# TensorE schedule of the product units: four units interleaved over the contraction tiles for products with readiness waits, the FFN groups and the PLE stage

A Trainium2 kernel in raw Bass, reviewed for correctness before it was run.

## The reference

~~~python
import jax, jax.numpy as jnp
from jax import lax
import numpy as np
D_MODEL = 1024
BATCH = 1
SEQ = 512
DEPTH = 2
CHUNK = 64
N_A_LAYERS = DEPTH // 2
N_B_LAYERS = DEPTH - N_A_LAYERS
GMLP_BLOCK = 128
GMLP_WIDTH = D_MODEL
GMLP_GROUPS = 8
GMLP_GROUP_DIM = GMLP_WIDTH // GMLP_GROUPS
ATTN_HEADS = 16
HEAD_DIM = D_MODEL // ATTN_HEADS
LEFT_CHUNKS = 8
BAND_CHUNKS = LEFT_CHUNKS + 1
BAND = BAND_CHUNKS * CHUNK
REL_CLIP = 256
FFN_HIDDEN = 4 * D_MODEL
RMS_EPS = 1e-6
LN_EPS = 1e-5
NEG_INF = -1e30
def rms_norm(x, g):
    xf = x.astype(jnp.float32)
    y = xf * lax.rsqrt(jnp.mean(xf * xf, axis=-1, keepdims=True) + RMS_EPS)
    return (y * g.astype(jnp.float32)).astype(x.dtype)
def layer_norm(x, g, b):
    xf = x.astype(jnp.float32)
    mu = jnp.mean(xf, axis=-1, keepdims=True)
    xc = xf - mu
    var = jnp.mean(xc * xc, axis=-1, keepdims=True)
    y = xc * lax.rsqrt(var + LN_EPS) * g.astype(jnp.float32) + b.astype(jnp.float32)
    return y.astype(x.dtype)
def gmlp_spatial_gating(h, w_in, ln_g, ln_b, w_s, b_s, w_out):
    bsz, seq, _ = h.shape
    nblk = seq // GMLP_BLOCK
    uv = jax.nn.gelu(h @ w_in)
    u, v = jnp.split(uv, 2, axis=-1)
    v = layer_norm(v, ln_g, ln_b)
    v = v.reshape(bsz, nblk, GMLP_BLOCK, GMLP_GROUPS, GMLP_GROUP_DIM)
    chunk_id = jnp.arange(GMLP_BLOCK) // CHUNK
    mask = chunk_id[:, None] >= chunk_id[None, :]
    w_masked = jnp.where(mask[None], w_s, jnp.zeros((), w_s.dtype))
    sv = jnp.einsum('gij,bnjgd->bnigd', w_masked, v)
    sv = sv + jnp.transpose(b_s)[None, None, :, :, None]
    gate = sv.reshape(bsz, seq, GMLP_WIDTH)
    return (u * gate) @ w_out
def shared_kv_band(h, kv_norm_g, w_k, w_v):
    bsz, seq, _ = h.shape
    nc = seq // CHUNK
    hn = rms_norm(h, kv_norm_g)
    k = (hn @ w_k).reshape(bsz, nc, CHUNK, ATTN_HEADS, HEAD_DIM)
    v = (hn @ w_v).reshape(bsz, nc, CHUNK, ATTN_HEADS, HEAD_DIM)
    def band(t):
        tp = jnp.pad(t, ((0, 0), (LEFT_CHUNKS, 0), (0, 0), (0, 0), (0, 0)))
        tb = jnp.stack([tp[:, o:o + nc] for o in range(BAND_CHUNKS)], axis=2)
        return tb.reshape(bsz, nc, BAND, ATTN_HEADS, HEAD_DIM)
    key_chunk = jnp.arange(nc)[:, None] + jnp.arange(BAND_CHUNKS)[None, :] - LEFT_CHUNKS
    valid = jnp.repeat(key_chunk >= 0, CHUNK, axis=1)
    return band(k), band(v), valid
def relative_bias(table):
    q_pos = jnp.arange(CHUNK)[:, None] + LEFT_CHUNKS * CHUNK
    k_pos = jnp.arange(BAND)[None, :]
    idx = jnp.clip(q_pos - k_pos, -REL_CLIP, REL_CLIP) + REL_CLIP
    return table[:, idx]
def chunk_band_attention(h, w_q, rel_table, w_o, k_band, v_band, valid):
    bsz, seq, _ = h.shape
    nc = seq // CHUNK
    q = (h @ w_q).reshape(bsz, nc, CHUNK, ATTN_HEADS, HEAD_DIM)
    s = jnp.einsum('bcqhd,bckhd->bchqk', q, k_band).astype(jnp.float32)
    s = s * (HEAD_DIM ** -0.5) + relative_bias(rel_table).astype(jnp.float32)[None, None]
    s = jnp.where(valid[None, :, None, None, :], s, NEG_INF)
    p = jax.nn.softmax(s, axis=-1).astype(h.dtype)
    o = jnp.einsum('bchqk,bckhd->bcqhd', p, v_band).reshape(bsz, seq, D_MODEL)
    return o @ w_o
def sq_relu_mlp(h, w_up, w_down):
    return jnp.square(jax.nn.relu(h @ w_up)) @ w_down
def first_inputs(seed: int = 0) -> dict:
    key = jax.random.key(seed)
    ks = jax.random.split(key, 16)
    nrm = jax.random.normal
    D, W, G, H = D_MODEL, GMLP_WIDTH, GMLP_GROUPS, ATTN_HEADS
    return {
        "x": nrm(ks[0], (BATCH, SEQ, D), jnp.float32),
        "norm_g": 1.0 + 0.1 * nrm(ks[1], (DEPTH, 4, D), jnp.float32),
        "a_w_in": nrm(ks[2], (N_A_LAYERS, D, 2 * W), jnp.float32) * D ** -0.5,
        "a_ln_g": 1.0 + 0.1 * nrm(ks[3], (N_A_LAYERS, W), jnp.float32),
        "a_ln_b": 0.02 * nrm(ks[4], (N_A_LAYERS, W), jnp.float32),
        "a_w_s": nrm(ks[5], (N_A_LAYERS, G, GMLP_BLOCK, GMLP_BLOCK), jnp.float32) * GMLP_BLOCK ** -0.5,
        "a_b_s": 1.0 + 0.1 * nrm(ks[6], (N_A_LAYERS, G, GMLP_BLOCK), jnp.float32),
        "a_w_out": nrm(ks[7], (N_A_LAYERS, W, D), jnp.float32) * W ** -0.5,
        "kv_norm_g": 1.0 + 0.1 * nrm(ks[8], (D,), jnp.float32),
        "w_k": nrm(ks[9], (D, D), jnp.float32) * D ** -0.5,
        "w_v": nrm(ks[10], (D, D), jnp.float32) * D ** -0.5,
        "b_w_q": nrm(ks[11], (N_B_LAYERS, D, D), jnp.float32) * D ** -0.5,
        "b_rel_bias": 0.5 * nrm(ks[12], (N_B_LAYERS, H, 2 * REL_CLIP + 1), jnp.float32),
        "b_w_o": nrm(ks[13], (N_B_LAYERS, D, D), jnp.float32) * D ** -0.5,
        "w_up": nrm(ks[14], (DEPTH, D, FFN_HIDDEN), jnp.float32) * D ** -0.5,
        "w_down": nrm(ks[15], (DEPTH, FFN_HIDDEN, D), jnp.float32) * FFN_HIDDEN ** -0.5,
    }
def first_block(x, norm_g, a_w_in, a_ln_g, a_ln_b, a_w_s, a_b_s, a_w_out,
              kv_norm_g, w_k, w_v, b_w_q, b_rel_bias, b_w_o, w_up, w_down):
    h = x
    k_band = v_band = valid = None
    for layer in range(DEPTH):
        g = norm_g[layer]
        if layer < N_A_LAYERS:
            m = gmlp_spatial_gating(rms_norm(h, g[0]), a_w_in[layer], a_ln_g[layer],
                                    a_ln_b[layer], a_w_s[layer], a_b_s[layer], a_w_out[layer])
        else:
            if layer == N_A_LAYERS:
                k_band, v_band, valid = shared_kv_band(h, kv_norm_g, w_k, w_v)
            j = layer - N_A_LAYERS
            m = chunk_band_attention(rms_norm(h, g[0]), b_w_q[j], b_rel_bias[j], b_w_o[j],
                                     k_band, v_band, valid)
        h = h + rms_norm(m, g[1])
        f = sq_relu_mlp(rms_norm(h, g[2]), w_up[layer], w_down[layer])
        h = h + rms_norm(f, g[3])
    return h
DEPTH_2 = 1
Q_BLOCK = 128
ROPE_THETA = 10000.0
EPS = 1e-6
GN_EPS = 1e-5
NEG_BIG = -1e30
A_HEADS = 8
A_HEAD_DIM = 64
IDX_HEADS = 8
IDX_DIM = 64
TOPK_MAX = 256
A_WIDTH = A_HEADS * A_HEAD_DIM
R_HEADS = 4
R_QK_DIM = 128
R_V_DIM = 256
R_WIDTH = R_HEADS * R_V_DIM
D_FF = 2816
PLE_DIM = 256
IN_SPLITS = (
    A_HEADS * A_HEAD_DIM,
    A_HEAD_DIM,
    A_HEAD_DIM,
    IDX_HEADS * IDX_DIM,
    IDX_DIM,
    IDX_HEADS,
    R_HEADS * R_QK_DIM,
    R_HEADS * R_QK_DIM,
    R_HEADS * R_V_DIM,
    R_HEADS * R_V_DIM,
    D_MODEL,
    D_MODEL,
)
IN_WIDTH = sum(IN_SPLITS)
def rms_norm_2(x, g):
    xf = x.astype(jnp.float32)
    y = xf * lax.rsqrt(jnp.mean(xf * xf, axis=-1, keepdims=True) + EPS)
    return (y * g.astype(jnp.float32)).astype(x.dtype)
def swiglu(x, w_gate, w_up, w_down):
    return (jax.nn.silu(x @ w_gate) * (x @ w_up)) @ w_down
def rope(t, pos):
    half = t.shape[-1] // 2
    inv = ROPE_THETA ** (-jnp.arange(half, dtype=jnp.float32) / half)
    ang = pos.astype(jnp.float32)[..., None] * inv
    cos = jnp.cos(ang)[:, :, None, :]
    sin = jnp.sin(ang)[:, :, None, :]
    t1 = t[..., :half].astype(jnp.float32)
    t2 = t[..., half:].astype(jnp.float32)
    return jnp.concatenate([t1 * cos - t2 * sin, t2 * cos + t1 * sin], axis=-1).astype(t.dtype)
def dsa_attention(q, k, v, q_idx, k_idx, w_idx, n_sel):
    b, s = q.shape[0], q.shape[1]
    nb = s // Q_BLOCK
    key_pos = jnp.arange(s)
    k_idx32 = k_idx.astype(jnp.float32)
    def to_blocks(t):
        return jnp.moveaxis(t.reshape((b, nb, Q_BLOCK) + t.shape[2:]), 1, 0)
    def one_block(args):
        qb, qib, wb, blk = args
        qpos = blk * Q_BLOCK + jnp.arange(Q_BLOCK)
        visible_end = (qpos // CHUNK + 1) * CHUNK
        admissible = key_pos[None, :] < visible_end[:, None]
        rel = jax.nn.relu(jnp.einsum('bqhd,bsd->bqhs', qib.astype(jnp.float32), k_idx32))
        score = jnp.einsum('bqhs,bqh->bqs', rel, wb.astype(jnp.float32))
        score = jnp.where(admissible[None], score, NEG_BIG)
        top_val, top_pos = lax.top_k(score, n_sel)
        valid = top_val > 0.5 * NEG_BIG
        k_sel = jax.vmap(lambda kb, ib: kb[ib])(k, top_pos)
        v_sel = jax.vmap(lambda vb, ib: vb[ib])(v, top_pos)
        logits = jnp.einsum('bqhd,bqkd->bqhk', qb, k_sel).astype(jnp.float32) * (A_HEAD_DIM ** -0.5)
        logits = jnp.where(valid[:, :, None, :], logits, NEG_BIG)
        probs = jax.nn.softmax(logits, axis=-1).astype(v.dtype)
        return jnp.einsum('bqhk,bqkd->bqhd', probs, v_sel)
    out = lax.map(one_block, (to_blocks(q), to_blocks(q_idx), to_blocks(w_idx), jnp.arange(nb)))
    return jnp.moveaxis(out, 0, 1).reshape(b, s, -1)
def retention(q, k, v):
    b, s, h, dk = q.shape
    dv = v.shape[-1]
    n = s // CHUNK
    log_gamma = jnp.log1p(-jnp.exp2(-5.0 - jnp.arange(h, dtype=jnp.float32)))
    idx = jnp.arange(CHUNK, dtype=jnp.float32)
    decay_intra = jnp.exp(log_gamma[:, None, None] * jnp.abs(idx[:, None] - idx[None, :]))
    decay_q = jnp.exp(log_gamma[None, :] * (idx[:, None] + 1.0))
    decay_k = jnp.exp(log_gamma[None, :] * (CHUNK - 1.0 - idx[:, None]))
    decay_chunk = jnp.exp(log_gamma * CHUNK)
    qc = q.reshape(b, n, CHUNK, h, dk)
    kc = (k * (dk ** -0.5)).reshape(b, n, CHUNK, h, dk)
    vc = v.reshape(b, n, CHUNK, h, dv)
    scores = jnp.einsum('bnihd,bnjhd->bnhij', qc, kc) * decay_intra
    y_intra = jnp.einsum('bnhij,bnjhe->bnihe', scores, vc)
    kv = jnp.einsum('bnjhd,bnjhe,jh->nbhde', kc, vc, decay_k)
    def step(state, kv_n):
        return decay_chunk[None, :, None, None] * state + kv_n, state
    _, prev = lax.scan(step, jnp.zeros((b, h, dk, dv), jnp.float32), kv)
    y_cross = jnp.einsum('bnihd,nbhde->bnihe', qc, prev) * decay_q[None, None, :, :, None]
    return (y_intra + y_cross).reshape(b, s, h, dv)
def group_norm_heads(y, g):
    mean = jnp.mean(y, axis=-1, keepdims=True)
    var = jnp.mean(jnp.square(y - mean), axis=-1, keepdims=True)
    yn = (y - mean) * lax.rsqrt(var + GN_EPS)
    return yn.reshape(y.shape[0], y.shape[1], -1) * g.astype(jnp.float32)
def second_inputs(seed: int = 0) -> dict:
    key = jax.random.key(seed)
    ks = jax.random.split(key, 24)
    f32 = jnp.float32
    def w(k, shape, fan_in, scale=1.0):
        return jax.random.normal(k, shape, f32) * (scale * fan_in ** -0.5)
    def gain(k, shape):
        return 1.0 + 0.05 * jax.random.normal(k, shape, f32)
    offsets = jax.random.randint(ks[2], (BATCH, 1), 0, 4096)
    positions = (offsets + jnp.arange(SEQ)[None, :]).astype(jnp.int32)
    return {
        'x': jax.random.normal(ks[0], (BATCH, SEQ, D_MODEL), f32),
        'p': jax.random.normal(ks[1], (DEPTH_2, BATCH, SEQ, PLE_DIM), f32),
        'positions': positions,
        'ffn1_norm': gain(ks[3], (DEPTH_2, D_MODEL)),
        'ffn1_w_gate': w(ks[4], (DEPTH_2, D_MODEL, D_FF), D_MODEL),
        'ffn1_w_up': w(ks[5], (DEPTH_2, D_MODEL, D_FF), D_MODEL),
        'ffn1_w_down': w(ks[6], (DEPTH_2, D_FF, D_MODEL), D_FF, 0.5),
        'mix_norm': gain(ks[7], (DEPTH_2, D_MODEL)),
        'w_in': w(ks[8], (DEPTH_2, D_MODEL, IN_WIDTH), D_MODEL),
        'ret_gn': gain(ks[9], (DEPTH_2, R_WIDTH)),
        'w_branch_a': w(ks[10], (DEPTH_2, A_WIDTH, D_MODEL), A_WIDTH),
        'w_branch_b': w(ks[11], (DEPTH_2, R_WIDTH, D_MODEL), R_WIDTH),
        'w_out': w(ks[12], (DEPTH_2, D_MODEL, D_MODEL), D_MODEL, 0.5),
        'ffn2_norm': gain(ks[13], (DEPTH_2, D_MODEL)),
        'ffn2_w_gate': w(ks[14], (DEPTH_2, D_MODEL, D_FF), D_MODEL),
        'ffn2_w_up': w(ks[15], (DEPTH_2, D_MODEL, D_FF), D_MODEL),
        'ffn2_w_down': w(ks[16], (DEPTH_2, D_FF, D_MODEL), D_FF, 0.5),
        'ple_norm': gain(ks[17], (DEPTH_2, D_MODEL)),
        'w_ple_gate': w(ks[18], (DEPTH_2, D_MODEL, D_MODEL), D_MODEL),
        'w_ple_proj': w(ks[19], (DEPTH_2, PLE_DIM, D_MODEL), PLE_DIM, 0.5),
        'final_norm': gain(ks[20], (D_MODEL,)),
    }
def second_block(x, p, positions, ffn1_norm, ffn1_w_gate, ffn1_w_up, ffn1_w_down,
              mix_norm, w_in, ret_gn, w_branch_a, w_branch_b, w_out,
              ffn2_norm, ffn2_w_gate, ffn2_w_up, ffn2_w_down,
              ple_norm, w_ple_gate, w_ple_proj, final_norm):
    b, s, _ = x.shape
    n_sel = min(TOPK_MAX, s // 4)
    split_points = []
    acc = 0
    for sz in IN_SPLITS[:-1]:
        acc += sz
        split_points.append(acc)
    h = x
    for i in range(DEPTH_2):
        h = h + 0.5 * swiglu(rms_norm_2(h, ffn1_norm[i]), ffn1_w_gate[i], ffn1_w_up[i], ffn1_w_down[i])
        u = rms_norm_2(h, mix_norm[i])
        z = u @ w_in[i]
        (aq, ak, av, iq, ik, iw, rq, rk, rv, rg, ga, gb) = jnp.split(z, split_points, axis=-1)
        aq = rope(aq.reshape(b, s, A_HEADS, A_HEAD_DIM), positions)
        ak = rope(ak[:, :, None, :], positions)[:, :, 0, :]
        iq = rope(iq.reshape(b, s, IDX_HEADS, IDX_DIM), positions) * (IDX_DIM ** -0.5)
        ik = rope(ik[:, :, None, :], positions)[:, :, 0, :]
        iw = iw * (IDX_HEADS ** -0.5)
        y_a = dsa_attention(aq, ak, av, iq, ik, iw, n_sel)
        rq = rope(rq.reshape(b, s, R_HEADS, R_QK_DIM), positions).astype(jnp.float32)
        rk = rope(rk.reshape(b, s, R_HEADS, R_QK_DIM), positions).astype(jnp.float32)
        rv = rv.reshape(b, s, R_HEADS, R_V_DIM).astype(jnp.float32)
        y_r = group_norm_heads(retention(rq, rk, rv), ret_gn[i]).astype(x.dtype) * jax.nn.silu(rg)
        merged = jax.nn.sigmoid(ga) * (y_a @ w_branch_a[i]) + jax.nn.sigmoid(gb) * (y_r @ w_branch_b[i])
        h = h + merged @ w_out[i]
        h = h + 0.5 * swiglu(rms_norm_2(h, ffn2_norm[i]), ffn2_w_gate[i], ffn2_w_up[i], ffn2_w_down[i])
        gate = jax.nn.sigmoid(rms_norm_2(h, ple_norm[i]) @ w_ple_gate[i])
        h = h + gate * (p[i] @ w_ple_proj[i])
    return rms_norm_2(h, final_norm)
def setup_inputs(seed=0):
    out = dict(first_inputs(seed))
    for name, value in second_inputs(seed + 1).items():
        if name != "x":
            out[name + "_2"] = value
    return out
def reference(
    x, norm_g, a_w_in, a_ln_g, a_ln_b, a_w_s, a_b_s, a_w_out, kv_norm_g, w_k, w_v, b_w_q,
    b_rel_bias, b_w_o, w_up, w_down, p_2, positions_2, ffn1_norm_2, ffn1_w_gate_2, ffn1_w_up_2,
    ffn1_w_down_2, mix_norm_2, w_in_2, ret_gn_2, w_branch_a_2, w_branch_b_2, w_out_2,
    ffn2_norm_2, ffn2_w_gate_2, ffn2_w_up_2, ffn2_w_down_2, ple_norm_2, w_ple_gate_2,
    w_ple_proj_2, final_norm_2,
):
    x = first_block(
        x, norm_g, a_w_in, a_ln_g, a_ln_b, a_w_s, a_b_s, a_w_out, kv_norm_g, w_k, w_v, b_w_q,
        b_rel_bias, b_w_o, w_up, w_down,
    )
    return second_block(
        x, p_2, positions_2, ffn1_norm_2, ffn1_w_gate_2, ffn1_w_up_2, ffn1_w_down_2, mix_norm_2,
        w_in_2, ret_gn_2, w_branch_a_2, w_branch_b_2, w_out_2, ffn2_norm_2, ffn2_w_gate_2,
        ffn2_w_up_2, ffn2_w_down_2, ple_norm_2, w_ple_gate_2, w_ple_proj_2, final_norm_2,
    )
_drawn_inputs = setup_inputs
def setup_inputs(seed=0):
    import zlib
    import numpy as np
    out = dict(_drawn_inputs(seed))
    spreads = {}
    factors = {'a_ln_b': 6.324,
     'ffn1_norm_2': 8.0,
     'mix_norm_2': 4.918,
     'ret_gn_2': 8.0,
     'ffn2_norm_2': 8.0,
     'ple_norm_2': 64.0,
     'p_2': 3.166,
     'w_ple_gate_2': 4.689,
     'w_ple_proj_2': 3.167}
    for name, (base, spread) in spreads.items():
        noise = np.random.default_rng([zlib.crc32(name.encode()), seed]).standard_normal(out[name].shape)
        drawn = base * np.exp(spread * noise) if base else spread * noise
        out[name] = __import__('jax').numpy.asarray(drawn.astype(out[name].dtype))
    for name, factor in factors.items():
        out[name] = (out[name] * factor).astype(out[name].dtype)
    return out
~~~

## The kernel before

This version passed the check below.

Parts that the change does not touch are left out, as marked.

~~~python
from contextlib import ExitStack, contextmanager
import concourse.bass as bass
from concourse import mybir
F32 = mybir.dt.float32
F32R = mybir.dt.float32r
I32 = mybir.dt.int32
ALU = mybir.AluOpType
ACT = mybir.ActivationFunctionType
AX = mybir.AxisListType.X
P = 128
SEQ = 512
D = 1024
DT = D // P
TT = SEQ // P
SLOTS = 4
UNIT = DT * P
CH = 64
HD = 64
FFN_A = 4096 // P
FFN_B = 2816 // P
NEG = -1e30
TAKEN = -3e38
TWO_PI = 6.283185307179586
# ... lines 24 to 26 left out
PI_DOWN = 3.1415925
ROUND = 12582912.0
(G_MIX0, G_MIX0_OUT, G_FFN0, G_FFN0_OUT, G_MIX1, G_MIX1_OUT, G_FFN1, G_FFN1_OUT, G_KV,
 G_B_FFN1, G_B_MIX, G_B_FFN2, G_B_PLE, G_B_FINAL, G_RET) = range(15)
C_EPS6, C_EPS5, C_INV64, C_SIGN64, C_INV128, C_SIGN128 = range(6)
def groups_of(tiles):
    return [min(DT, tiles - g) for g in range(0, tiles, DT)]
PRODUCTS = (("gmlp_v", 8), ("gmlp_u", 8), ("gmlp_out", 8), ("ffn_a0", 2 * FFN_A),
# ... lines 35 to 38 left out
FIRST = {name: sum(n for _, n in PRODUCTS[:k]) for k, (name, _) in enumerate(PRODUCTS)}
UNITS = sum(n for _, n in PRODUCTS)
# ... lines 41 to 51 left out
class Count:
    def __init__(self, sem, n=0):
        self.sem, self.n, self.terms = sem, n, []
    def now(self, back=0):
        value = self.n - back
        for i, per in self.terms:
# ... lines 58 to 63 left out
@contextmanager
def loop(eng, times, counts):
    counts = [(c, per) for c, per in counts if per]
    starts = [c.n for c, _ in counts]
# ... lines 68 to 75 left out
def program(nc, xT, weights, gains, cols, lng, lnb, bs, wsT, rel, pos, ident_d, decay, pT, out):
    with ExitStack() as ctx:
        def at(name, kb, shape, dt=F32):
            return nc.alloc_sbuf_tensor_at(name, shape, dt, offset=16512 + int(kb * 1024))
        H = at("H", 0, [P, DT, SEQ])
        M = at("M", 16, [P, DT, SEQ])
        VT = at("VT", 16, [P, TT, D])
        MGL = at("MGL", 16, [P, DT, SEQ], F32R)
        XH = at("XH", 32, [P, DT, SEQ], F32R)
        XL = at("XL", 48, [P, DT, SEQ], F32R)
        BIAS = at("BIAS", 32, [P, 16, SEQ])
        HH = at("HH", 64, [P, DT, SEQ], F32R)
        HL = at("HL", 80, [P, DT, SEQ], F32R)
        LNG = at("LNG", 64, [P, D])
        LNB = at("LNB", 68, [P, D])
        BS = at("BS", 72, [P, DT, P])
        WST = at("WST", 76, [P, DT, P])
        AQIQ = at("AQIQ", 64, [P, 8, SEQ])
        AK = at("AK", 80, [P, SEQ])
        IK = at("IK", 82, [P, SEQ])
        AVW = at("AVW", 84, [P, TT, P])
        SC = at("SC", 86, [P, 1280])
        MK = at("MK", 91, [P, 1280])
        DECAY = at("DECAY", 64, [P, 4, SEQ])
        YN = at("YN", 72, [P, TT, 256])
        RAW = at("RAW", 96, [P, SLOTS, UNIT])
        WH = at("WH", 112, [P, SLOTS, UNIT], F32R)
        WL = at("WL", 128, [P, SLOTS, UNIT], F32R)
        R1 = at("R1", 144, [P, DT, SEQ])
        MGH = at("MGH", 144, [P, DT, SEQ], F32R)
        PTH = at("PTH", 144, [P, 2, SEQ], F32R)
        PTL = at("PTL", 148, [P, 2, SEQ], F32R)
        PRAW = at("PRAW", 152, [P, 2, SEQ])
        R2 = at("R2", 160, [P, DT, SEQ])
        YAH = at("YAH", 160, [P, 4, SEQ], F32R)
        YAL = at("YAL", 168, [P, 4, SEQ], F32R)
        T = at("T", 176, [P, 4, SEQ])
        SS = at("SS", 184, [P, SEQ])
        RI = at("RI", 186, [P, SEQ])
        PB = at("PB", 188, [P, 3, SEQ])
        PTB = at("PTB", 194, [P, 2, SEQ])
        ROT = at("ROT", 188, [P, 4, SEQ])
        VP = at("VP", 198, [P, 2, TT, P])
        KR = at("KR", 198, [P, SEQ])
        POS = at("POS", 200, [P, SEQ], I32)
        IDENT = at("IDENT", 202, [P, P])
        ONES = at("ONES", 202.5, [P, P])
        GAIN = at("GAIN", 203, [P, 15 * DT])
        COL = at("COL", 203.5, [P, 8])
        RT = at("RT", 203.5625, [P, 8])
        NM = at("NM", 203.625, [P, 4])
        SUM = at("SUM", 203.6875, [P, 4])
        REC = at("REC", 203.75, [P, 4])
        TOP = at("TOP", 203.8125, [P, 8])
        BN = at("BN", 204, [P, TT, 2, 6])
        MV = at("MV", 204.25, [P, TT, 2])
        SD = at("SD", 204.3125, [P, 4])
        RSD = at("RSD", 204.375, [P, 4])
        QP, KP = T[:, 0:2, :], T[:, 2:4, :]
        COS64, SIN64, COS128, SIN128 = (ROT[:, n, :] for n in range(4))
        PS = ctx.enter_context(nc.psum_tensor("PS", [P, 8, SEQ], F32))
        def sem(name):
            return ctx.enter_context(nc.semaphore(name))
# ... lines 139 to 179 left out
        def _(sp):
            split = Count(weights_split)
            u = column = 0
            for times, widths in weight_plan():
                per = sum(widths)
                def body(i):
                    c = column
                    for s, w in enumerate(widths):
                        slot = (u + s) % SLOTS
                        sp.wait_ge(weights_split, split.next())
                        src = weights[:, c:c + w] if i is None else weights[:, bass.ds(i * per + c, w)]
                        sp.dma_start(RAW[:, slot, 0:w], src).then_inc(landed[slot], 16)
                        c += w
                if times == 1:
# ... lines 194 to 201 left out
        def _(pool):
# ... lines 203 to 209 left out
            for times, widths in weight_plan():
                def body():
                    for s, w in enumerate(widths):
                        slot = (u + s) % SLOTS
                        pool.wait_ge(landed[slot], land[slot].next(16))
                        pool.wait_ge(units_done, done.next())
                        raw = RAW[:, slot, 0:w]
                        nc.gpsimd.tensor_tensor(WH[:, slot, 0:w], raw, ONES[:, 0:1].to_broadcast([P, w]),
                                                ALU.mult).then_inc(high_split, 1)
                        pool.wait_ge(high_split, high.next())
                        nc.gpsimd.tensor_tensor(WL[:, slot, 0:w], raw, WH[:, slot, 0:w].bitcast(F32),
                                                ALU.subtract).then_inc(weights_split, 1)
                n = len(widths)
                if times == 1:
                    body()
                else:
                    with loop(pool, times, [(done, n), (high, n)] + [(x, 16) for x in land]):
                        body()
                u += times * n
        @block.tensor
        def _(pe):
            pe.sem_inc(units_done, SLOTS)
            split = Count(weights_split, SLOTS)
            bank = Count(evacuated)
            xr, hr = Count(x_ready), Count(h_ready)
            ss = Count(ss_ready)
            st, sr, pr, pt = Count(staged), Count(s_read), Count(p_ready), Count(pt_ready)
            def product(tiles, xh, xl, ready=None):
                slot = split.n % SLOTS
                pe.wait_ge(weights_split, split.next())
                pe.wait_ge(evacuated, bank.next())
                for k in range(tiles):
                    if ready is not None:
                        pe.wait_ge(ready.sem, ready.now(back=tiles - 1 - k))
                    w = slice(k * P, k * P + P)
                    nc.tensor.matmul(PS[:, slot, :], WH[:, slot, w], xh[:, k, :], start=(k == 0), stop=False)
                    nc.tensor.matmul(PS[:, slot, :], WH[:, slot, w], xl[:, k, :], start=False, stop=False)
                    last = nc.tensor.matmul(PS[:, slot, :], WL[:, slot, w], xh[:, k, :],
                                            start=False, stop=(k == tiles - 1))
                last.then_inc(units_done, 1)
            def products(xh, xl, ready=None):
                with loop(pe, 2, [(split, 4), (bank, 4)]):
                    for s in range(4):
                        product(DT, xh, xl, ready if s == 0 else None)
            def products_token_major(ready=None):
                with loop(pe, 2, [(split, 4), (bank, 4)]):
                    first = split.n
                    for q in range(4):
                        slot = split.n % SLOTS
                        pe.wait_ge(weights_split, split.next())
                        if q == 0:
                            pe.wait_ge(evacuated, bank.next(4))
                        for kk in range(2):
                            k = 2 * q + kk
                            if ready is not None:
                                pe.wait_ge(ready.sem, ready.now(back=DT - 1 - k))
                            w = slice(kk * SEQ, kk * SEQ + SEQ)
                            for j in range(TT):
                                tok = slice(j * P, j * P + P)
                                for n, (x, wt) in enumerate(((XH, WH), (XL, WH), (XH, WL))):
                                    last = nc.tensor.matmul(PS[:, (first + j) % SLOTS, :], x[:, k, tok],
                                                            wt[:, slot, w], start=(k == 0 and n == 0),
                                                            stop=(k == DT - 1 and n == 2))
                        last.then_inc(units_done, 1)
            def stat(token_major=False):
                pe.wait_ge(ss_ready, ss.next(DT))
                if token_major:
                    for j in range(TT):
                        nc.tensor.matmul(PS[:, 5, j:j + 1], SS[:, j * P:j * P + P], ONES[:, 0:1],
                                         start=True, stop=True)
                nc.tensor.matmul(PS[:, 4, :], ONES[:], SS[:], start=True, stop=True).then_inc(stat_ready, 1)
            def ffn(tiles, gated):
                sizes = groups_of(tiles)
                ups = 2 if gated else 1
                def group(size):
                    with loop(pe, size * ups // 4, [(split, 4), (bank, 4)]):
                        for s in range(4):
                            product(DT, XH, XL, xr if s == 0 else None)
                    hr.next(size)
                    with loop(pe, 2, [(split, 4), (bank, 4)]):
                        for s in range(4):
                            product(size, HH, HL, hr if s == 0 else None)
                per = 8 * ups + 8
                with loop(pe, len(sizes) - 1, [(split, per), (bank, per), (hr, DT)]):
                    group(DT)
                group(sizes[-1])
            def attention(rounds, k_of, v_of):
                pe.wait_ge(evacuated, bank.now() + SLOTS)
                with loop(pe, rounds, [(st, 2), (sr, 16), (pr, 16), (pt, 16), (hr, 2)]):
                    sr0, pr0, pt0 = sr.n, pr.n, pt.n
                    def scores(n):
                        a, hh, t = n // 8, n // 4 % 2, n % 4
                        if n % 8 == 0:
                            pe.wait_ge(staged, st.next())
                        if n >= 2:
                            sr.n = sr0 + n - 1
                            pe.wait_ge(s_read, sr.now())
                        r = slice(hh * HD, hh * HD + HD)
                        nc.tensor.matmul(PS[:, 4 + n % 2, 0:n_of(t)], QP[r, a, t * P:t * P + P],
                                         k_of(a)[r, 0:n_of(t)], start=True, stop=True).then_inc(s_done, 1)
                    def transposes(n):
                        pr.n = pr0 + n + 1
                        pe.wait_ge(p_ready, pr.now())
                        if n >= 2:
                            pt.n = pt0 + n - 1
                            pe.wait_ge(pt_ready, pt.now())
                        for k in range(n % 4 + 1):
                            last = nc.tensor.transpose(PS[:, 6 + n % 2, k * P:k * P + P],
                                                       PB[:, n % 3, k * P:k * P + P], IDENT[:])
                        last.then_inc(t_done, 1)
                    def values(n):
                        a, hh, t = n // 8, n // 4 % 2, n % 4
                        pt.n = pt0 + n + 1
                        pe.wait_ge(pt_ready, pt.now())
                        if n == 0:
                            pe.wait_ge(h_ready, hr.now())
                        for k in range(t + 1):
                            last = nc.tensor.matmul(PS[hh * HD:hh * HD + HD, a, t * P:t * P + P],
                                                    v_of(a, hh, k), PTB[:, n % 2, k * P:k * P + P],
                                                    start=(k == 0), stop=(k == t))
                        last.then_inc(pv_done, 1)
                    for n in range(19):
                        if n < 16:
# ... lines 333 to 335 left out
                        if n >= 3:
                            values(n - 3)
                    sr.n = sr0 + 16
                    hr.next(2)
            pe.wait_ge(in_const, 48)
            pe.wait_ge(ones_set, 1)
            stat(token_major=True)
            xr.next(DT)
            products_token_major(xr)
            products(XH, XL)
            pe.wait_ge(in_gmlp, 64)
            pe.wait_ge(v_normed, 1)
            for g in range(DT):
                if g >= 4:
                    pe.wait_ge(gate_read, g - 3)
                for n in range(TT):
                    last = nc.tensor.matmul(PS[:, 4 + g % 4, n * P:n * P + P], VT[:, n, g * P:g * P + P],
                                            WST[:, g, :], start=True, stop=True)
                last.then_inc(gate_done, 1)
            xr.next(DT)
            products(XH, XL, xr)
            stat()
            stat()
            xr.next(DT)
            ffn(FFN_A, False)
            stat()
            stat(token_major=True)
            xr.next(DT)
            products_token_major(xr)
            products(XH, XL)
            hr.next(DT)
            products(HH, HL, hr)
            attention(4, lambda a: KP[:, a, :], lambda a, hh, k: VP[:, a, k, hh * HD:hh * HD + HD])
            products(HH, HL, hr)
            stat()
            stat()
            xr.next(DT)
            ffn(FFN_A, False)
            stat()
            stat()
            xr.next(DT)
            ffn(FFN_B, True)
            stat(token_major=True)
            xr.next(DT)
            products(XH, XL, xr)
            for s in range(3):
                product(DT, XH, XL)
            pe.wait_ge(evacuated, bank.now() + SLOTS)
            for j in range(TT):
                last = nc.tensor.transpose(PS[:, 4, j * P:j * P + P], T[:, 0, j * P:j * P + P], IDENT[:])
            last.then_inc(avw_done, 1)
            pe.wait_ge(index_ready, 1)
            for n in range(32):
                t, h = n // 8, n % 8
                if n >= 4:
                    pe.wait_ge(relu_done, n - 3)
                r = slice(h % 2 * HD, h % 2 * HD + HD)
                nc.tensor.matmul(PS[:, 4 + n % 4, 0:n_of(t)], AQIQ[r, 4 + h // 2, t * P:t * P + P],
                                 IK[r, 0:n_of(t)], start=True, stop=True).then_inc(index_done, 1)
            products(XH, XL)
            products_token_major()
            attention(2, lambda a: AK[:, :], lambda a, hh, k: AVW[:, k, 0:HD])
            kr, sp_, ny, cp = Count(ret_k), Count(ret_p), Count(ret_n), Count(ret_c)
            with loop(pe, 4, [(kr, 1), (sp_, 4), (ny, 4)]) as h:
                pe.wait_ge(ret_k, kr.next())
                for k in range(TT):
                    nc.tensor.matmul(PS[:, 4 + k, 0:SEQ - k * P], KR[:, k * P:k * P + P],
                                     R1[:, bass.ds(2 * h, 1), k * P:SEQ], start=True, stop=True).then_inc(ret_s, 1)
                for t in range(TT):
                    pe.wait_ge(ret_p, sp_.next())
                    for k in range(t + 1):
                        last = nc.tensor.matmul(PS[:, t, 0:256], T[:, k, (t - k) * P:(t - k + 1) * P],
                                                VT[:, k, bass.ds(h * 256, 256)], start=(k == 0), stop=(k == t))
                    last.then_inc(ret_y, 1)
                for c in range(2):
                    for t in range(TT):
                        if c == 0:
                            pe.wait_ge(ret_n, ny.next())
                        last = nc.tensor.transpose(PS[:, 4 + c, t * P:t * P + P], YN[:, t, c * P:c * P + P],
                                                   IDENT[:])
                    last.then_inc(ret_t, 1)
            pe.wait_ge(ret_n, 16)
            products(XH, XL)
            pe.wait_ge(h_ready, hr.now())
            hr.next(DT)
            with loop(pe, 8, [(split, 4), (bank, 4)]):
                product(4, YAH, YAL)
                product(DT, XH, XL)
                product(DT, HH, HL, hr)
                product(DT, XH, XL)
            hr.next(DT)
            products(MGH, MGL, hr)
            stat()
            xr.next(DT)
            ffn(FFN_B, True)
            stat()
            xr.next(DT)
            hr.next(2)
            with loop(pe, 4, [(split, 4), (bank, 4)]):
                for s in range(2):
                    product(DT, XH, XL, xr if s == 0 else None)
                    product(2, PTH, PTL, hr)
            stat()
        @block.scalar
        def _(act):
            S = nc.scalar
            ev = Count(evacuated, SLOTS)
            hn, sq, sr = Count(residual), Count(sq_ready), Count(stat_ready)
            ta, me = Count(to_act), Count(act_self)
            td, pv, mx, hr = Count(t_done), Count(pv_done), Count(max_done), Count(h_ready)
            for dst, src, s in ((H, xT, in_x), (IDENT, ident_d, in_const), (GAIN, gains, in_const),
                                (COL, cols, in_const), (LNG, lng, in_gmlp), (LNB, lnb, in_gmlp),
                                (BS, bs, in_gmlp), (WST, wsT, in_gmlp)):
                act.dma_start(dst[:], src).then_inc(s, 16)
            def passed():
                act.sem_inc(act_go, 1)
            def square(src):
                if sq.n >= 2:
                    act.wait_ge(ss_ready, sq.now(back=1))
                S.activation(T[:, sq.n % 2, :], src, ACT.Square).then_inc(sq_ready, 1)
                sq.next()
            def pre_norm(gs, free, ready):
                for t in range(DT):
                    act.wait_ge(ready.sem, ready.next())
                    square(H[:, t, :])
                    if t == 0:
                        act.wait_ge(units_done, free + SLOTS)
                    for g, dst in gs:
                        S.activation(dst[:, t, :], H[:, t, :], ACT.Copy, scale=gain(g, t)).then_inc(xh_ready, 1)
            def branch_squares(first):
                ev.n = SLOTS + first
                for t in range(DT):
                    act.wait_ge(evacuated, ev.next())
                    square(M[:, t, :])
            def stat(token_major=False):
                act.wait_ge(stat_ready, sr.next())
                if token_major:
                    S.activation(RT[:, 0:4], PS[:, 5, 0:4], ACT.Sqrt, bias=col(C_EPS6), scale=1.0 / D)\
                     .then_inc(root_ready, 1)
                S.activation(RI[:], PS[:, 4, :], ACT.Sqrt, bias=col(C_EPS6), scale=1.0 / D).then_inc(root_ready, 1)
            def ffn(first, tiles, gated):
                sizes = groups_of(tiles)
                ev.n = SLOTS + first
# ... lines 479 to 503 left out
            def attention(rounds, stage, oh):
                with loop(act, rounds, [(mx, 16), (td, 16), (pv, 16)]) as i:
                    stage(i)
                    mx0, td0, pv0 = mx.n, td.n, pv.n
                    for n in range(18):
                        if n < 16:
                            t = n % 4
                            mx.n = mx0 + n + 1
                            act.wait_ge(max_done, mx.now())
                            p = PB[:, n % 3, 0:n_of(t)]
                            S.activation(p, p, ACT.Exp, bias=NM[:, t:t + 1],
                                         accum_out=SUM[:, t:t + 1]).then_inc(exp_done, 1)
                        if n >= 2:
                            c = n - 2
                            td.n = td0 + c + 1
                            act.wait_ge(t_done, td.now())
                            if c >= 2:
                                pv.n = pv0 + c - 1
                                act.wait_ge(pv_done, pv.now())
                            S.activation(PTB[:, c % 2, 0:n_of(c % 4)], PS[:, 6 + c % 2, 0:n_of(c % 4)],
                                         ACT.Copy).then_inc(pt_ready, 1)
                        if n in (11, 17):
                            a = (n - 11) // 6
                            pv.n = pv0 + 8 * a + 8
                            act.wait_ge(pv_done, pv.now())
                            passed()
                            S.activation(oh[:, bass.ds(i * 2 + a, 1), :], PS[:, a:a + 1, :], ACT.Copy)\
# ... lines 531 to 533 left out
            for t in range(DT):
                square(H[:, t, :])
                S.activation(XH[:, t, :], H[:, t, :], ACT.Copy, scale=gain(G_MIX0, t)).then_inc(xh_ready, 1)
            stat(token_major=True)
            for j in range(2 * TT):
# ... lines 539 to 546 left out
            for g in range(DT):
                act.wait_ge(to_act, ta.next())
                S.activation(XH[:, g, :], T[:, g % 2, :], ACT.Copy).then_inc(xh_ready, 1)
            branch_squares(FIRST["gmlp_out"])
            stat()
# ... lines 552 to 557 left out
            stat(token_major=True)
            act.wait_ge(units_done, FIRST["att_q"] + SLOTS)
            for h in range(0, 16, 2):
                act.dma_start(BIAS[:, h:h + 2, :], rel[:, h:h + 2, :]).then_inc(in_bias, 16)
# ... lines 562 to 586 left out
            def swap_halves(half):
                for b in range(0, P, half):
                    o = b + half if b // half % 2 == 0 else b - half
                    last = S.activation(T[o:o + half, 1, :], T[b:b + half, 0, :], ACT.Copy)
                last.then_inc(act_out, 1)
            ev.n = SLOTS + FIRST["mix_heads"]
            with loop(act, 2, [(ev, 4)]):
# ... lines 594 to 615 left out
            attention(2, stage_q, YAH)
            act.wait_ge(h_ready, 2 * FFN_A + 2 * DT + FFN_B + 4)
            act.dma_start(DECAY[:], decay).then_inc(in_decay, 16)
            mv, cp = Count(ret_mv), Count(ret_c)
# ... lines 620 to 626 left out
            for f in range(DT):
                act.wait_ge(evacuated, ev.next())
                S.activation(T[:, 1, :], T[:, 0, :], ACT.Silu).then_inc(act_out, 1)
                act.wait_ge(to_act, ta.next())
                S.activation(HH[:, f, :], T[:, 2, :], ACT.Copy).then_inc(act_out, 1)
            with loop(act, 8, [(ev, 4), (ta, 1)]) as f:
                for s in range(2):
# ... lines 634 to 645 left out
            for k in range(2):
                S.activation(PTH[:, k, :], PRAW[:, k, :], ACT.Copy).then_inc(act_out, 1)
            ev.n = SLOTS + FIRST["ple"]
            for t in range(DT):
# ... lines 650 to 660 left out
        def _(dve):
            dve.sem_inc(evacuated, SLOTS)
            V = nc.vector
# ... lines 664 to 673 left out
            def unit():
                slot = done.n % SLOTS
                dve.wait_ge(units_done, done.next())
                return PS[:, slot, :]
            def add_square(first):
                if not first:
                    dve.wait_ge(ss_ready, ss.now())
                slot = sq.n % 2
                dve.wait_ge(sq_ready, sq.next())
                if first:
                    V.tensor_copy(SS[:], T[:, slot, :]).then_inc(ss_ready, 1)
                else:
                    V.tensor_tensor(SS[:], SS[:], T[:, slot, :], ALU.add).then_inc(ss_ready, 1)
                ss.next()
            def pre_tile(t, gs):
                add_square(t == 0)
                for g, dh, dl, ready in gs:
                    dve.wait_ge(xh_ready, xh.next())
                    V.scalar_tensor_tensor(dl[:, t, :], H[:, t, :], gain(g, t), dh[:, t, :].bitcast(F32),
                                           ALU.mult, ALU.subtract).then_inc(ready, 1)
            def rinv(token_major=False):
                if token_major:
                    dve.wait_ge(root_ready, rr.next())
# ... lines 697 to 712 left out
            def branch(added):
                for t in range(DT):
# ... lines 715 to 719 left out
                    add_square(t == 0)
            def ffn(tiles, gated, tail):
                sizes = groups_of(tiles)
                def low(i, n, s, src):
                    dve.wait_ge(act_out, ao.next())
                    f = bass.ds(i * n + s, 1)
                    V.tensor_tensor(HL[:, f, :], T[:, src:src + 1, :], HH[:, f, :].bitcast(F32),
                                    ALU.subtract).then_inc(h_ready, 1)
                def up_plain(n):
                    with loop(dve, n // 4, [(done, 4), (ao, 4)]) as i:
# ... lines 730 to 734 left out
                def up_gated(n):
                    with loop(dve, n // 2, [(done, 4), (ao, 4)]) as i:
                        for s in range(2):
# ... lines 738 to 740 left out
                            V.tensor_tensor(T[:, 3, :], src, RI[:], ALU.mult).then_inc(evacuated, 1)
                            dve.wait_ge(evacuated, done.now())
                            dve.wait_ge(act_out, ao.next())
                            V.tensor_tensor(T[:, 2, :], T[:, 3, :], T[:, 1, :], ALU.mult).then_inc(to_act, 1)
# ... lines 745 to 759 left out
            def half_step(gs):
                for t in range(DT + 1):
                    if t < DT:
                        src = unit()
                        z = T[:, 2 + t % 2, :]
                        V.tensor_tensor(z, src, M[:, t, :], ALU.add).then_inc(evacuated, 1)
                        dve.wait_ge(evacuated, done.now())
                        V.scalar_tensor_tensor(H[:, t, :], z, 0.5, H[:, t, :], ALU.mult, ALU.add)\
                         .then_inc(residual, 1)
                    if t:
                        pre_tile(t - 1, gs)
            def attention(rounds, add, dh, dl):
                with loop(dve, rounds, [(sd, 16), (ex, 16), (td, 16), (oh, 2), (me, 16)]) as i:
                    sd0, td0 = sd.n, td.n
                    for n in range(18):
                        if n < 16:
                            t = n % 4
                            sd.n = sd0 + n + 1
                            dve.wait_ge(s_done, sd.now())
                            if n >= 3:
                                td.n = td0 + n - 2
                                dve.wait_ge(t_done, td.now())
                            add(i, n, PB[:, n % 3, 0:n_of(t)], PS[:, 4 + n % 2, 0:n_of(t)]).then_inc(s_read, 1)
                            dve.wait_ge(s_read, sd.now())
                            V.tensor_reduce(NM[:, t:t + 1], PB[:, n % 3, 0:n_of(t)], axis=AX, op=ALU.max,
                                            negate=True).then_inc(max_done, 1)
                        if 1 <= n < 17:
                            m = n - 1
# ... lines 788 to 790 left out
                            V.tensor_scalar(PB[:, m % 3, 0:n_of(t)], PB[:, m % 3, 0:n_of(t)], REC[:, t:t + 1],
                                            None, ALU.mult).then_inc(p_ready, 1)
                        if n in (12, 17):
                            a = (n - 12) // 5
                            f = bass.ds(i * 2 + a, 1)
                            dve.wait_ge(oh_ready, oh.next())
                            V.tensor_tensor(dl[:, f, :], PS[:, a:a + 1, :], dh[:, f, :].bitcast(F32),
                                            ALU.subtract).then_inc(h_ready, 1)
                    sd.n, td.n = sd0 + 16, td0 + 16
            dve.wait_ge(in_x, 16)
# ... lines 801 to 803 left out
            rinv(token_major=True)
            dve.wait_ge(ri_ready, ri.now())
            for half in range(2):
                first = done.n
                dve.wait_ge(units_done, done.next(4))
                for j in range(TT):
                    if half:
# ... lines 811 to 813 left out
            for j in range(TT):
# ... lines 815 to 817 left out
                last = V.bn_aggr(MV[:, j, :], BN[:, j, :, :])
            last.then_inc(to_act, 1)
            dve.wait_ge(in_gmlp, 64)
            V.memset(WST[CH:P, :, 0:CH], 0.0)
            dve.wait_ge(act_out, ao.next())
            link(V.reciprocal(RSD[:], SD[:]))
            for j in range(TT):
# ... lines 825 to 827 left out
                last = V.tensor_tensor(v, v, LNB[:], ALU.add)
            last.then_inc(v_normed, 1)
            for f in range(DT):
                if f >= 4:
# ... lines 832 to 834 left out
            for g in range(DT + 1):
# ... lines 836 to 843 left out
                if g:
                    dve.wait_ge(xh_ready, xh.next())
                    V.tensor_tensor(XL[:, g - 1, :], T[:, (g - 1) % 2, :], XH[:, g - 1, :].bitcast(F32),
                                    ALU.subtract).then_inc(x_ready, 1)
# ... lines 848 to 855 left out
            def token_major(half, to):
                first = done.n
                dve.wait_ge(units_done, done.next(4))
                for j in range(TT):
                    V.tensor_scalar(VT[:, j, half * SEQ:half * SEQ + SEQ], PS[:, (first + j) % SLOTS, :],
                                    RT[:, 4 + j:5 + j], None, ALU.mult).then_inc(evacuated, 1)
            token_major(0, VT)
            token_major(1, VT)
# ... lines 864 to 894 left out
            for n, (inv, sign) in enumerate(((C_INV64, C_SIGN64), (C_INV128, C_SIGN128))):
# ... lines 896 to 899 left out
                for part in (TWO_PI_1, TWO_PI_2, TWO_PI_3):
                    link(V.scalar_tensor_tensor(a, k, -part, a, ALU.mult, ALU.add))
                V.tensor_scalar(a, a, PI_DOWN, -PI_DOWN, ALU.min, ALU.max).then_inc(to_act, 1)
                dve.wait_ge(act_out, ao.next())
                link(V.tensor_scalar(a, a, TWO_PI / 4, None, ALU.add))
                link(V.tensor_scalar(k, a, PI_DOWN, -TWO_PI, ALU.is_gt, ALU.mult))
                link(V.tensor_tensor(a, a, k, ALU.add))
                V.tensor_scalar(a, a, PI_DOWN, -PI_DOWN, ALU.min, ALU.max).then_inc(to_act, 1)
                sine = ROT[:, 2 * n + 1, :]
                V.tensor_scalar(sine, sine, col(sign), None, ALU.mult)
                dve.wait_ge(act_out, ao.next())
            ffn(FFN_B, True, lambda: half_step(x_parts(G_B_MIX)))
            rinv(token_major=True)
            def rotate(dst, cos, sin, scale, between=None):
                V.tensor_tensor(T[:, 0, :], unit(), RI[:], ALU.mult).then_inc(evacuated, 1)
                dve.wait_ge(evacuated, done.now())
                V.scalar_tensor_tensor(T[:, 2, :], T[:, 0, :], scale, cos, ALU.mult, ALU.mult)
                if between:
# ... lines 918 to 920 left out
                last = V.tensor_tensor(dst, T[:, 2:3, :], T[:, 3:4, :], ALU.add)
                last.then_inc(dve_self, 1)
                me.next()
            with loop(dve, 2, [(done, 4), (ao, 4), (me, 8)]) as i:
# ... lines 925 to 934 left out
            for n in range(32):
# ... lines 936 to 939 left out
                if h == 0:
                    V.tensor_scalar(s, T[:, n % 2, 0:n_of(t)], w, None, ALU.mult).then_inc(index_added, 1)
                else:
                    dve.wait_ge(index_added, n)
# ... lines 944 to 946 left out
            for t in range(TT):
                s = SC[:, off(t):off(t) + n_of(t)]
                link(V.memset(s[0:CH, n_of(t) - CH:n_of(t)], NEG))
                if t:
                    link(V.tensor_copy(MK[:, off(t):off(t) + n_of(t)], s))
            def take(first, rounds):
                for r in range(first, first + rounds):
                    t = 1 + r // 16
# ... lines 955 to 977 left out
            with loop(dve, 4, [(rs, 4), (ry, 4), (rd, 1), (rt, 2), (me, 5)]) as h:
# ... lines 979 to 983 left out
                for t in range(TT):
# ... lines 985 to 987 left out
                    last = V.bn_aggr(MV[:, t, :], BN[:, t, 0, :])
                last.then_inc(ret_mv, 1)
                dve.wait_ge(ret_sd, rd.next())
                link(V.reciprocal(RSD[:], SD[:]))
# ... lines 992 to 998 left out
            for f in range(DT):
# ... lines 1000 to 1004 left out
                V.tensor_tensor(HL[:, f, :], T[:, 2, :], HH[:, f, :].bitcast(F32), ALU.subtract)\
                 .then_inc(h_ready, 1)
            with loop(dve, 8, [(done, 4), (ao, 3), (me, 2)]) as f:
                V.tensor_copy(T[:, 0, :], unit()).then_inc(evacuated, 1)
# ... lines 1009 to 1017 left out
                V.tensor_tensor(MGL[:, bass.ds(f, 1), :], T[:, 3:4, :], MGH[:, bass.ds(f, 1), :].bitcast(F32),
                                ALU.subtract).then_inc(h_ready, 1)
            for t in range(DT + 1):
                if t < DT:
# ... lines 1022 to 1027 left out
            for k in range(2):
                dve.wait_ge(act_out, ao.next())
                V.tensor_tensor(PTL[:, k, :], PRAW[:, k, :], PTH[:, k, :].bitcast(F32), ALU.subtract)\
                 .then_inc(h_ready, 1)
            for t in range(DT):
                V.tensor_tensor(T[:, 2, :], unit(), RI[:], ALU.mult).then_inc(evacuated, 1)
# ... lines 1034 to 1043 left out
INPUTS = ("xT", "weights", "gains", "cols", "lng", "lnb", "bs", "wsT", "rel", "pos", "ident", "decay", "pT")
def lay_out(i):
# ... lines 1046 to 1120 left out
    for half, inv, sign in ((32, C_INV64, C_SIGN64), (64, C_INV128, C_SIGN128)):
        freq = np.power(f32(10000.0), -np.arange(half, dtype=f32) / f32(half))
        cols[:, inv] = np.tile(freq, P // half)
# ... lines 1124 to 1138 left out
def kernel(**inputs):
# ... lines 1140 to 1145 left out
    for name in INPUTS:
        a = np.ascontiguousarray(laid[name])
        arrays["in_" + name] = a
        ap = nc.dram_tensor("in_" + name, a.shape, mybir.dt.from_np(a.dtype), kind="ExternalInput").ap()
        args.append(ap)
    out = nc.dram_tensor("out_0", (P, DT, SEQ), F32, kind="ExternalOutput").ap()
# ... lines 1152 to 1156 left out
~~~

## The change

Where a product's input tiles arrive one at a time, the TensorE program should use each tile for four output units as soon as it arrives, instead of finishing one unit while the others wait. A new helper `together` runs four units with the contraction tile as the outer loop, each unit in its own PSUM bank, and lines shallower units up so that all four finish on the last tile in unit order. `products`, the first up group and every down group of `ffn`, and the first four PLE units use it. Later units read inputs already known to be ready, so their readiness waits are dropped.

~~~diff
--- before.py
+++ after.py
@@ -246,12 +246,38 @@
                     nc.tensor.matmul(PS[:, slot, :], WH[:, slot, w], xl[:, k, :], start=False, stop=False)
                     last = nc.tensor.matmul(PS[:, slot, :], WL[:, slot, w], xh[:, k, :],
                                             start=False, stop=(k == tiles - 1))
                 last.then_inc(units_done, 1)
+            def together(*units):
+                first = split.n
+                deepest = max(tiles for tiles, *_ in units)
+                for k in range(deepest):
+                    for s, (tiles, xh, xl, ready) in enumerate(units):
+                        slot = (first + s) % SLOTS
+                        kk = k - (deepest - tiles)
+                        if k == 0:
+                            pe.wait_ge(weights_split, split.next())
+                            pe.wait_ge(evacuated, bank.next())
+                        if kk < 0:
+                            continue
+                        if s == 0 or kk == 0:
+                            pe.wait_ge(ready.sem, ready.now(back=tiles - 1 - kk))
+                        w = slice(kk * P, kk * P + P)
+                        nc.tensor.matmul(PS[:, slot, :], WH[:, slot, w], xh[:, kk, :], start=(kk == 0), stop=False)
+                        nc.tensor.matmul(PS[:, slot, :], WH[:, slot, w], xl[:, kk, :], start=False, stop=False)
+                        last = nc.tensor.matmul(PS[:, slot, :], WL[:, slot, w], xh[:, kk, :],
+                                                start=False, stop=(kk == tiles - 1))
+                        if kk == tiles - 1:
+                            last.then_inc(units_done, 1)
             def products(xh, xl, ready=None):
-                with loop(pe, 2, [(split, 4), (bank, 4)]):
+                if ready is not None:
+                    together(*[(DT, xh, xl, ready)] * 4)
                     for s in range(4):
-                        product(DT, xh, xl, ready if s == 0 else None)
+                        product(DT, xh, xl)
+                else:
+                    with loop(pe, 2, [(split, 4), (bank, 4)]):
+                        for s in range(4):
+                            product(DT, xh, xl)
             def products_token_major(ready=None):
                 with loop(pe, 2, [(split, 4), (bank, 4)]):
                     first = split.n
                     for q in range(4):
@@ -280,18 +306,21 @@
                 nc.tensor.matmul(PS[:, 4, :], ONES[:], SS[:], start=True, stop=True).then_inc(stat_ready, 1)
             def ffn(tiles, gated):
                 sizes = groups_of(tiles)
                 ups = 2 if gated else 1
-                def group(size):
-                    with loop(pe, size * ups // 4, [(split, 4), (bank, 4)]):
+                def group(size, first=False):
+                    if first:
+                        together(*[(DT, XH, XL, xr)] * 4)
+                    with loop(pe, size * ups // 4 - first, [(split, 4), (bank, 4)]):
                         for s in range(4):
-                            product(DT, XH, XL, xr if s == 0 else None)
+                            product(DT, XH, XL)
                     hr.next(size)
-                    with loop(pe, 2, [(split, 4), (bank, 4)]):
-                        for s in range(4):
-                            product(size, HH, HL, hr if s == 0 else None)
+                    together(*[(size, HH, HL, hr)] * 4)
+                    for s in range(4):
+                        product(size, HH, HL)
                 per = 8 * ups + 8
-                with loop(pe, len(sizes) - 1, [(split, per), (bank, per), (hr, DT)]):
+                group(DT, first=True)
+                with loop(pe, len(sizes) - 2, [(split, per), (bank, per), (hr, DT)]):
                     group(DT)
                 group(sizes[-1])
             def attention(rounds, k_of, v_of):
                 pe.wait_ge(evacuated, bank.now() + SLOTS)
@@ -365,9 +394,10 @@
             products(XH, XL)
             hr.next(DT)
             products(HH, HL, hr)
             attention(4, lambda a: KP[:, a, :], lambda a, hh, k: VP[:, a, k, hh * HD:hh * HD + HD])
-            products(HH, HL, hr)
+            pe.wait_ge(h_ready, hr.now())
+            products(HH, HL)
             stat()
             stat()
             xr.next(DT)
             ffn(FFN_A, False)
@@ -430,12 +460,13 @@
             ffn(FFN_B, True)
             stat()
             xr.next(DT)
             hr.next(2)
-            with loop(pe, 4, [(split, 4), (bank, 4)]):
+            together((DT, XH, XL, xr), (2, PTH, PTL, hr), (DT, XH, XL, xr), (2, PTH, PTL, hr))
+            with loop(pe, 3, [(split, 4), (bank, 4)]):
                 for s in range(2):
-                    product(DT, XH, XL, xr if s == 0 else None)
-                    product(2, PTH, PTL, hr)
+                    product(DT, XH, XL)
+                    product(2, PTH, PTL)
             stat()
         @block.scalar
         def _(act):
             S = nc.scalar
~~~

## The check

The check is the build for the chip, then a run in the instruction-level simulator with its race detector on. The run must end, and the outputs must be finite and agree with the reference within bounds. The ways it can end:

A. it passes
B. a data race: two accesses to the same memory (SBUF, PSUM or DRAM) that nothing orders, a PSUM bank conflict among them
C. a semaphore race: a wait that different increments can meet, or an increment or clear that is not ordered with a wait and can change what the wait sees
D. deadlock or hang: instructions wait on each other for ever, whether the build finds the cycle, the simulator stops, or the run times out
E. NaN or inf turns up in an output or on the way
F. wrong values: finite, but they differ from the reference by more than the check allows
G. a read of memory that was never written or still holds another tile's data, or an access out of bounds
H. the build refuses the kernel: no space, an operand or instruction that the hardware rules do not allow, or a check of the builder such as low-precision accumulation
I. the chip stops the program with an error

## The review, before the run

**Inputs against their readiness counts (highest risk).** `together` waits for an input tile only under `if s == 0 or kk == 0`. With four identical units this is enough. Unit 0 waits `ready.now(back=tiles - 1 - kk)` at every k, and units 1 to 3 read the same tile later on the same in-order engine. This covers `[(DT, XH, XL, xr)] * 4`, `[(size, HH, HL, hr)] * 4` and `products(MGH, MGL, hr)`.

The PLE call mixes two inputs: `together((DT, XH, XL, xr), (2, PTH, PTL, hr), (DT, XH, XL, xr), (2, PTH, PTL, hr))`. Here `deepest` is 8, so the two-tile units start at k = 6.
- k = 6, s = 1: kk = 0, so the wait is `hr.now(back=1)`, the total minus one. Only the first PT tile is proved ready.
- k = 6, s = 3: kk = 0, the same value again.
- k = 7, s = 0: the wait is on `xr`, not on `hr`.
- k = 7, s = 1 and s = 3: kk = 1 and s is not 0, so there is no wait. The matmuls read `PTH[:, 1, :]` and `PTL[:, 1, :]`.

The final `h_ready` value is therefore never awaited before tile 1 is read. The old `product(2, PTH, PTL, hr)` waited for it at its own k = 1.

**Can another wait cover that tile?** VectorE writes `PTL[:, k, :]` in `for k in range(2)`, each with `.then_inc(h_ready, 1)`. This follows the second FFN, whose tail produces the last `x_ready` counts, so `xr` says nothing about PTL. The `evacuated` waits at k = 0 concern the FFN down units, which are also earlier on VectorE. `weights_split` comes from GpSimd.

ScalarE's copy into `PTH[:, 1, :]` reaches TensorE only through VectorE's second `act_out` wait and that second increment, so it is unordered too. The 36 or more matmuls before this point probably make the values right in time, but no semaphore orders the accesses. The later PLE loop drops its `hr` wait as well.

**PSUM banks.** The four units use `(first + s) % SLOTS`, four distinct banks, so the interleaved accumulation groups do not clear each other's written-bits; the Trainium skill's "PSUM — Partial Sum Buffer" gives one bank as the free-dimension reach of that clear. Each unit waits `evacuated` before its first write. `stat` stays in banks 4 and 5.

**After the first attention.** Bank 1 is still being read for the last heads. The added `pe.wait_ge(h_ready, hr.now())` covers both reads, because VectorE increments after its PSUM read and after `oh_ready`. Safe.

**Order of units_done.** Equal depths finish s = 0 to 3 at the last k. The mixed depths also finish at k = 7, in unit order. Consumers and the weight ring see the same sequence.

**Counts.** For FFN_A, one `together` plus one loop trip of four gives 8 up units, then 4 + 4 down. Groups are 1 + 2 + 1 = 4. For gated FFN_B, 4 + 3·4 = 16 up, then 8 down; groups are 1 + 1 + 1, the last with 12 up units and 6 tiles. `per` is 16 or 24, `hr` adds 8 per full group (6 for the last group of FFN_B), and the slot phase holds modulo 4. PLE: 4 + 3·4 = 16 units.

**Deadlock.** At k = 0 the helper needs four split weight slots and four free banks. All depend on units already issued, and no ready tile depends on a unit inside the same `together`. Safe.

**Build.** `loop` now gets a trip count of 1 (plain up, FFN_B middle group); its omitted body could object, a small risk. Shapes, dtypes and start/stop flags match `product`.

**Numerics.** Each bank keeps its former accumulation order.

Least trust: the condition `if s == 0 or kk == 0` in the PLE call.

Chances: A 0.11, B 0.80, C 0.02, D 0.02, E 0.005, F 0.015, G 0.01, H 0.015, I 0.005.

Forecast: B.

## The result

The version failed with a data race.

~~~text
RaceCondition: Single-core race (core 0)
READ(PTH_75) without proper synchronization with prior op WRITE(PTH_75) which is Activation instruction #817, but this READ is only synchronized with Activation instructions through #816.
Prior Instruction I-9924 : ACT Activation out=[dt.float32r@PTH_75_set+512:[[1024, 128], [1, 512]]] in=[dt.float32@PRAW_77_set+512:[[1024, 128], [1, 512]], 0, 1, 0] func=ActivationFunctionType.Copy  update:S[act_out]++1
Current Instruction I-8215 :  PE Matmult out=[dt.float32@PS_set:[[4096, 128], [1, 512]]] in=[dt.float32r@PTH_75_set+512:[[1024, 128], [1, 512]], dt.float32r@WH_71_set+128:[[4096, 128], [1, 128]]] start_tensor_calc=False stop_tensor_calc=False tile_size=(128, 128) tile_position=(0, 0) 
~~~

## The repair

A later version passed the same check. Against the failing version:

~~~diff
--- before.py
+++ after.py
@@ -253,19 +253,19 @@
                 for k in range(deepest):
                     for s, (tiles, xh, xl, ready) in enumerate(units):
                         slot = (first + s) % SLOTS
                         kk = k - (deepest - tiles)
                         if k == 0:
                             pe.wait_ge(weights_split, split.next())
                             pe.wait_ge(evacuated, bank.next())
                         if kk < 0:
                             continue
-                        if s == 0 or kk == 0:
+                        if all(ready is not before for *_, before in units[:s]):
                             pe.wait_ge(ready.sem, ready.now(back=tiles - 1 - kk))
                         w = slice(kk * P, kk * P + P)
                         nc.tensor.matmul(PS[:, slot, :], WH[:, slot, w], xh[:, kk, :], start=(kk == 0), stop=False)
                         nc.tensor.matmul(PS[:, slot, :], WH[:, slot, w], xl[:, kk, :], start=False, stop=False)
                         last = nc.tensor.matmul(PS[:, slot, :], WL[:, slot, w], xh[:, kk, :],
                                                 start=False, stop=(kk == tiles - 1))
                         if kk == tiles - 1:
                             last.then_inc(units_done, 1)
             def products(xh, xl, ready=None):
~~~

## Why

**The fault.** In `together` the readiness wait is guarded by `if s == 0 or kk == 0`. Unit 0 waits for every one of its tiles, and each other unit waits only for its first. That is enough when units 1 to 3 read the same input as unit 0, which the PLE call breaks: `together((DT, XH, XL, xr), (2, PTH, PTL, hr), (DT, XH, XL, xr), (2, PTH, PTL, hr))`.

**Trace.** `deepest` is 8, so a two-tile unit has kk = k - 6.
- k = 6, s = 1: kk = 0, and the wait is `hr.now(back=1)`, the final count minus one. It proves tile 0.
- k = 6, s = 3: the same value again.
- k = 7, s = 0: the wait is on `xr`.
- k = 7, s = 1: kk = 1, so there is no wait, and `PTH[:, 1, :]` is read.

The old `product(2, PTH, PTL, hr)` waited at each of its own k values, so it asked for the full count before tile 1.

**The message.** The operand `PTH_75_set+512` is tile 1, and `WH_71_set+128` is slot 0 with kk = 1. `split` starts at 4, and the shown TensorE code advances it by multiples of four except for the three units of `for s in range(3)`. So `first` is 3 modulo 4 in the PLE call, and slot 0 belongs to s = 1. `start_tensor_calc=False` and the WH operand match its first matmul at k = 7, the first read of tile 1.

The only route in the code shown from ScalarE's copy to this read is `act_out`, then VectorE's `dve.wait_ge(act_out, ao.next())`, then the `h_ready` increment on the PTL subtraction. TensorE had awaited only the first of the two increments. ScalarE's two PTH copies are adjacent in the code, so "only synchronized with Activation instructions through #816" fits tile 0 as #816 and tile 1 as #817. The number of the tile 0 copy is inferred. The message also shows that the `xr` wait at k = 7 did not cover the copy.

**The repair.** The new condition is `all(ready is not before for *_, before in units[:s])`. The first unit that names a given readiness count now waits at each of its tiles.
- s = 0: the list is empty, so it waits on `xr` at every k.
- s = 1: `hr` differs from `xr`, so it waits on `hr` at k = 6 (final count minus one) and at k = 7 (final count).
- s = 2 and s = 3: their counts were already named, so they do not wait. TensorE runs in order and they follow the waiting unit within the same k.

The wait at k = 7, s = 1 is what removes the race. It is a cure: the awaited `h_ready` increment follows VectorE's write of `PTL[:, 1, :]` and its wait for ScalarE's copy. The later PLE loop, which has no `hr` wait, is covered by the same wait.

In the calls with four equal units, the repaired line only drops the repeated waits at kk = 0 for s = 1 to 3, which unit 0 had already met. That effect has nothing to do with the race. No other line changes, and the repaired version passed.

**Not settled.** The run stopped at the PTH read. The next matmul reads `PTL[:, 1, :]`, which by the code was unordered in the same way, but no message shows it. Nor does any run show whether the unordered read would have returned old bytes.

## On a chip

It could do harm: the Trainium skill's "Trainium Architecture — The Big Picture" says that engines run in parallel and that unsynchronised access to the same memory is a real hazard. If TensorE reached tile 1 before ScalarE's copy or VectorE's subtraction had landed, it would multiply old bytes of that SBUF region and give wrong PLE values with nothing in the code to catch it. Whether the timing would let that happen is not shown.

## The review in hindsight

The forecast was right. The deciding step was to list every wait of the mixed call at k = 6 and k = 7 and to find that kk = 1 with s = 1 reaches neither half of `if s == 0 or kk == 0`. The tool named that read.

One remark is weak: "The 36 or more matmuls before this point probably make the values right in time". Those 36 run at k = 0 to 5, before the wait on `hr.now(back=1)` at k = 6, s = 1. After that wait only twelve matmuls precede the read: three each for s = 1, 2 and 3 at k = 6, and three for s = 0 at k = 7. If TensorE stalls on that wait, those twelve are its whole margin, so the count gives little support to "right in time".

The worry about a `loop` trip count of 1 came to nothing: the build reached the simulator, and the repaired version kept the same trip counts and passed.

## What to carry to other kernels

When units are interleaved and one unit's wait is to stand for the others, check that they all wait on the same count and read the same tiles; each distinct readiness count needs a wait up to the last tile read under it, unless an earlier wait already covers it. A wait for the final count minus one proves nothing about the last tile. When a per-tile wait becomes conditional, list for each call the (k, unit) pairs that skip it and name the earlier wait that covers each.
